# A change to a kernel

A Trainium2 kernel in raw Bass. Each change is traced through the code before it is run; then its result is given, and at the end why.

## The inputs

From the reference program:

~~~python
D_MODEL = 1024
BATCH = 1
SEQ = 256
DEPTH = 2
D_FF = 3 * D_MODEL
FFN_CONV = 3
N_BRANCH = 3
LRU_WIDTH = D_MODEL // 2
LRU_BLOCKS = 8
LRU_BLOCK_DIM = LRU_WIDTH // LRU_BLOCKS
LRU_CONV = 4
LRU_C = 8.0
DIFF_HEADS = 4
DIFF_HEAD_DIM = D_MODEL // 16
DIFF_WIDTH = DIFF_HEADS * 2 * DIFF_HEAD_DIM
ROT_DIM = DIFF_HEAD_DIM // 4
ROPE_THETA = 500000.0
Q_BLOCK = 128
RWKV_HEAD_DIM = 64
RWKV_WIDTH = D_MODEL // 2
RWKV_HEADS = RWKV_WIDTH // RWKV_HEAD_DIM
DECAY_LORA = 64
AAA_LORA = 64
GATE_LORA = 128
MV_LORA = 32
RWKV_COLS = 3 * RWKV_WIDTH + DECAY_LORA + AAA_LORA + GATE_LORA
NORM_EPS = 1e-6
SUBLN_EPS = 1e-5
GN_EPS = 64e-5
O_LX = N_BRANCH * D_MODEL
O_LY = O_LX + LRU_WIDTH
O_Q = O_LY + LRU_WIDTH
O_K = O_Q + DIFF_WIDTH
O_V = O_K + DIFF_WIDTH
O_RW = O_V + DIFF_WIDTH
IN_COLS = O_RW + RWKV_COLS
kernel_name = "hybrid_rglru_diffattn_rwkv7_adaln_block"
~~~

The reference program's inputs, by name, type and shape:

~~~text
x: float32 [1, 256, 1024]
c: float32 [1, 1024]
positions: int32 [1, 256]
w_mod: float32 [2, 1024, 6144]
b_mod: float32 [2, 6144]
norm1_g: float32 [2, 1024]
norm2_g: float32 [2, 1024]
final_g: float32 [1024]
w_in: float32 [2, 1024, 7424]
w_merge_a: float32 [2, 512, 1024]
w_merge_b: float32 [2, 512, 1024]
w_merge_c: float32 [2, 512, 1024]
w_out: float32 [2, 1024, 1024]
lru_conv_w: float32 [2, 4, 512]
lru_conv_b: float32 [2, 512]
lru_wa: float32 [2, 8, 64, 64]
lru_ba: float32 [2, 8, 64]
lru_wx: float32 [2, 8, 64, 64]
lru_bx: float32 [2, 8, 64]
lru_lambda: float32 [2, 512]
diff_lq1: float32 [2, 64]
diff_lk1: float32 [2, 64]
diff_lq2: float32 [2, 64]
diff_lk2: float32 [2, 64]
diff_subln_g: float32 [2, 128]
rwkv_mu: float32 [2, 1792]
rwkv_w0: float32 [2, 512]
rwkv_w2: float32 [2, 64, 512]
rwkv_a0: float32 [2, 512]
rwkv_a2: float32 [2, 64, 512]
rwkv_g2: float32 [2, 128, 512]
rwkv_kk: float32 [2, 512]
rwkv_ka: float32 [2, 512]
rwkv_rk: float32 [2, 8, 64]
rwkv_lnx_g: float32 [2, 512]
rwkv_lnx_b: float32 [2, 512]
rwkv_v0: float32 [1, 512]
rwkv_v1: float32 [1, 1024, 32]
rwkv_v2: float32 [1, 32, 512]
rwkv_vmu: float32 [1, 32]
ffn_up: float32 [2, 1024, 6144]
ffn_conv_w: float32 [2, 3, 6144]
ffn_conv_b: float32 [2, 6144]
ffn_down: float32 [2, 3072, 1024]
~~~

## The kernel

This version passes the check below. Parts that the changes do not touch are left out, as marked.

~~~python
import math
from contextlib import ExitStack
import numpy as np
import concourse.bass as bass
from concourse import mybir
ALU = mybir.AluOpType
ACT = mybir.ActivationFunctionType
F32 = mybir.dt.float32
F32R = mybir.dt.float32r
I32 = mybir.dt.int32
AX_X = mybir.AxisListType.X
P = 128
D = 1024
S = 256
L = 2
KT = D // P
W = 512
WT = W // P
FT = 3 * D // P
CH = 64
NCH = S // CH
RW, LR, AT, GA, MG, OU, UP, DN, PAIRS = 0, 7, 11, 17, 29, 35, 39, 63, 75
MLP = PAIRS - UP
FIRST = 16
SLOTS = 4
PAIR = 2048
_NAMES = [("n1g", 8), ("n2g", 8), ("bmod", 48), ("mu", 14), ("w0", 4), ("a0", 4), ("v0", 4), ("ba", 4), ("bx", 4),
          ("kk", 4), ("ka", 4), ("rk", 4), ("lng", 4), ("lnb", 4), ("vmu", 1), ("sub", 1), ("cw", 16), ("cb", 4),
          ("lam", 4), ("fw", 144), ("fb", 48), ("fg", 8), ("cc", 8)]
COL, NP = {}, 0
# ... lines 31 to 33 left out
(IDENT, BLOCKS, M_LOW, M_UP, M_UPI, M_L1, M_U1, M_U2, M_U4, M_U8, M_U16, M_U32, ROT) = range(13)
NMAT = 13
NEG0 = NMAT * P
RESET = NEG0 + 256
FREQ = RESET + 256
NC_ = FREQ + 1
WL, WG, WA, WX = 0, 512, 1024, 1536
SQ2PI = 2.0 * math.pi
MAGIC = 1.5 * 2.0 ** 23
# ... lines 43 to 45 left out
PI_IN = 3.1415925
EM05 = math.exp(-0.5)
def lambda_init(l):
    return 0.8 - 0.6 * math.exp(-0.3 * l)
def banks_of(g):
    l, k = divmod(g, PAIRS)
    if MG <= k < OU:
        return [(2 * (k - MG)) % 4, (2 * (k - MG) + 1) % 4]
    return [g % 4]
def _emptied():
    count, out = [0] * 4, []
    for g in range(L * PAIRS):
        out.append(list(count))
        if not DN <= g % PAIRS < PAIRS - 4:
            for b in banks_of(g):
                count[b] += 1
    return out
EMPTIED = _emptied()
FILL = [16] * 4 + [8] * 14
FILLED = np.cumsum(FILL) // 16
SCORES = [(0, 0, 0, 4), (0, 1, 0, 4), (1, 0, 0, 2), (1, 1, 0, 2), (1, 0, 2, 2), (1, 1, 2, 2)]
SCORE_BANK = [6, 7, 4, 5, 6, 7]
LEVELS = [M_U2, M_U4, M_U8, M_U16, M_U32]
def solve_steps():
    steps = [("ak", 0, 0, 4), ("ak", 1, 0, 5), ("n", 0, 0, 6), ("n", 1, 0, 7), ("nt", 0, 0, 4), ("nt", 1, 0, 5)]
    other = 6
    for v in range(len(LEVELS)):
        for kind in ("m", "x", "xt"):
            if kind == "xt" and v == len(LEVELS) - 1:
                continue
            for par in (0, 1):
                steps.append((kind, par, v, other + par))
            other = 10 - other
    return steps
STEPS = solve_steps()
NSTEP = len(STEPS)
def step_no(kind, par, v):
    return next(i for i, s in enumerate(STEPS) if s[:3] == (kind, par, v))
def trunk_kernel(nc, wmain, wmod, small, v1v2, params, consts, lqk, x_t, positions, y_t):
    ctx = ExitStack()
    with ctx:
        def sb(name, shape, dt=F32):
            return ctx.enter_context(nc.sbuf_tensor(name, shape, dt))
        def sem(name):
            return ctx.enter_context(nc.semaphore(name))
        X = sb("X", [P, KT, S])
        H = sb("H", [P, KT, S])
# ... lines 93 to 95 left out
        C = sb("C", [P, NC_])
        PR = sb("PR", [P, L, NP])
        PH = sb("PH", [P, L, 20])
        SW = sb("SW", [P, 2048])
        COS = sb("COS", [P, S])
        SIN = sb("SIN", [P, S])
        at_g = nc.sbuf_base
        G = sb("G", [P, FT, S])
        at_r = nc.sbuf_base
        R = sb("R", [P, 24, S])
        at_k = nc.sbuf_base + WT * S * 4
        ZS = sb("ZS", [P, 12, S])
        AB = sb("AB", [P, WT, S])
        KK = sb("KK", [P, WT, S])
        GG = sb("GG", [P, WT, S])
        BON = sb("BON", [P, WT, S])
        E = sb("E", [P, WT, S])
        WY = sb("WY", [P, 2, W])
        at_y = nc.sbuf_base
        YA = sb("YA", [P, WT, S])
        YB = sb("YB", [P, WT, S])
        at_tk = nc.sbuf_base
        TK = sb("TK", [P, 16, S])
        WH = nc.alloc_sbuf_tensor_at("WH", [P, 2, PAIR], F32R, offset=at_k)
        WLO = nc.alloc_sbuf_tensor_at("WLO", [P, 2, PAIR], F32R, offset=at_k + 16 * S * 4)
        HH = nc.alloc_sbuf_tensor_at("HH", [P, KT, S], F32R, offset=at_y)
        HL = nc.alloc_sbuf_tensor_at("HL", [P, KT, S], F32R, offset=at_tk + 8 * S * 4)
        GH = nc.alloc_sbuf_tensor_at("GH", [P, FT, S], F32R, offset=at_g)
        GL = nc.alloc_sbuf_tensor_at("GL", [P, FT, S], F32R, offset=at_r)
        RT = sb("RT", [P, S])
# ... lines 126 to 131 left out
        MIDS, GF, MX, LSUM = 24, 40, 52, 60
        FH = 68
        ps = ctx.enter_context(nc.psum_tensor("ps", [P, 8, 512], F32))
        V_, K_, R_ = ZS[:, 0:4, :], ZS[:, 4:8, :], ZS[:, 8:12, :]
        LD, CUM = G[:, 14:18, :], G[:, 18:22, :]
        V1 = G[:, 22, :].rearrange("p (k m) -> p k m", k=KT)
        V2 = YB[:, 0:2, :].rearrange("p a b -> p (a b)")
        ZX, XC, LRA, LRI = TK[:, 0:4, :], TK[:, 4:8, :], TK[:, 8:12, :], TK[:, 12:16, :]
        QK, VR = R[:, 0:8, :], R[:, 8:12, :]
        VF = R[:, 0:4, :]
        AVT = R[:, 12:16, :].rearrange("p a b -> p (a b)").rearrange("p (t w) -> p t w", t=2)
        S0 = R[:, 16:20, :].rearrange("p a b -> p (a b)").rearrange("p (c h k) -> p c h k", c=2, h=4)
        S1 = TK[:, 8:16, :].rearrange("p (c h) k -> p c h k", c=2)
        PT = R[:, 0:8, :].rearrange("p (t h) q -> p t h q", t=2)
        def tok(i):
            return TK[:, 4 * i:4 * i + 4, :].rearrange("p a b -> p (a b)").rearrange("p (t w) -> p t w", t=2)
        AT_, BT_, KT_, VT_ = tok(0), tok(1), tok(2), tok(3)
        def mats(a, b):
            return R[:, a:b, :].rearrange("p a b -> p (a b)").rearrange("p (g j s) -> p g j s", j=4, s=P)
        TTm, Nm, Tm, Mm = mats(0, 8), mats(8, 12), mats(12, 16), mats(16, 20)
# ... lines 152 to 155 left out
        GM = [ge[:, 0], ge[:, 1], ga[:, 0]]
        ST = ga[:, 1]
        UB = TK[:, 0:4, :].rearrange("p (u t) s -> p u t s", u=2)
        TP = TK[:, 4:6, :]
        def first_blocks(g):
            buf, i = ((G, g), (R, g - 3), (TK, g - 6))[(g >= 3) + (g >= 6)]
            return buf[:, 8 * i:8 * i + 8, :].rearrange("p (n a) b -> p n (a b)", n=2)
        def mat(i):
            return C[:, i * P:(i + 1) * P]
        def col(l, name, i=0, n=1):
            return PR[:, l, COL[name] + i:COL[name] + i + n]
        def flat(ap):
            return ap.rearrange("p a b -> p (a b)")
        def over(ap, n):
            return ap.unsqueeze(1).broadcast_to([ap.shape[0], n, ap.shape[1]])
        def along(ap, n):
            return ap.unsqueeze(2).broadcast_to([ap.shape[0], ap.shape[1], n])
        def quad(b):
            return ps[:, b, :].rearrange("p (j s) -> p j s", j=4)
        def half(ap, v, odd):
            s_ = 2 << v
            if len(ap.shape) == 2:
                return ap.rearrange("p (n two s) -> p n two s", two=2, s=s_)[:, :, odd, :]
            return ap.rearrange("p j (n two s) -> p j n two s", two=2, s=s_)[:, :, :, odd, :]
        def packed(b, v):
            return ps[:, b, 0:256].rearrange("p (j n s) -> p j n s", j=4, s=2 << v)
        def duo(b):
            return ps[:, b, :].rearrange("p (t s) -> p t s", t=2)
        s_w = [sem(f"pair_landed{i}") for i in range(SLOTS)]
        s_m = [sem(f"mod_block_landed{i}") for i in range(2)]
        s_first = [sem(f"first_mod_blocks_landed{i}") for i in range(8)]
        s_pr, s_x = sem("parameters_landed"), sem("x_landed")
        s_par, s_sw, s_v12 = sem("constants_landed"), sem("small_weights_landed"), sem("value_lora_landed")
        s_out = sem("output_written")
        pair_done = sem("pair_done")
# ... lines 191 to 196 left out
        step = sem("dve_step")
# ... lines 198 to 216 left out
        tk_mm, tk_ev = sem("operands_turned"), sem("operands_by_position")
        t_mm, t_ev, t_init, w1_mm, w1_ev = (sem("solve_products"), sem("solve_read"), sem("solve_begun"),
                                            sem("akv_summed"), sem("akv_ready"))
        zy_mm, zy_ev, rb_mm, rb_ev = sem("zy_summed"), sem("zy_ready"), sem("read_products"), sem("read_ready")
        gm_ready = sem("state_factors_ready")
        u_mm, u_ready, s_mm, st_ready, o_mm, o_ev = (sem("u_summed"), sem("u_ready"), sem("state_summed"),
                                                     sem("state_ready"), sem("out_summed"), sem("out_ready"))
        gn_mm, gn_c, gn_sq, gn_rt, yc_ready = (sem("norm_summed"), sem("centred"), sem("centred_squared"),
                                               sem("norm_rooted"), sem("yc_ready"))
        m_zeroed = sem("level_buffer_zeroed")
        gn_inv = sem("norm_inverse_root")
        mg_ready = sem("merged_ready")
        cv_step = sem("first_taps_done")
        u_begun, cv_done, gl_done, g_ready = sem("conv_begun"), sem("conv_done"), sem("gelu_done"), sem("hidden_split")
        hi_ready, lo_ready, half_done = sem("weights_high_ready"), sem("weights_low_ready"), sem("half_pair_done")
        hh_ready, hl_ready, g_prod, gh_ready = (sem("input_high_ready"), sem("input_low_ready"), sem("hidden_multiplied"),
                                                sem("hidden_high_ready"))
        n_step, n_astep = [0], [0]
        def tick(n):
            n[0] += 1
            return 1
# ... lines 238 to 248 left out
            def pair(g):
                if g >= PAIRS and g < PAIRS + SLOTS:
                    sp.wait_ge(lo_ready, 2 * (g - UP - SLOTS + 1))
                elif g >= SLOTS:
                    sp.wait_ge(pair_done, g - SLOTS + 1)
                sp.dma_start(ring[:, g % SLOTS, :], wmain[g]).then_inc(s_w[g % SLOTS], 16)
# ... lines 255 to 284 left out
        def _(pool):
            pool.memset(SW[:, WA:WA + 2 * W], 0.0).then_inc(bd_zero, 1)
            pool.memset(sm[:, ONE1:ONE1 + 1], 1.0).then_inc(bd_zero, 1)
            pool.memset(sm[:, EPS6:EPS6 + 1], 1e-6).then_inc(bd_zero, 1)
            pool.memset(sm[:, EPS5:EPS5 + 1], 1e-5).then_inc(bd_zero, 1)
            pool.memset(sm[:, EPSG:EPSG + 1], 64e-5).then_inc(bd_zero, 1)
            pool.memset(ones[:, :], 1.0).then_inc(bd_zero, 1)
            def mod_blocks(a, b):
                for n in range(a, b):
                    if n >= FIRST + 2:
                        pool.wait_ge(mod_used, n - 1)
                    pool.dma_start(mring[:, n % 2, :], wmod[n]).then_inc(s_m[n % 2], 16)
            for l in range(L):
                m0 = FIRST + 48 * l
                mod_blocks(m0 + 2 * l, m0 + 18)
                for tt in range(2):
                    base = NSTEP * (2 * l + tt)
                    if tt:
                        pool.wait_ge(t_mm, base)
                    else:
                        pool.wait_ge(yb_ready, 2 * (l + 1))
                    for par in range(2):
                        pool.memset(Ml[0][:, par], 0.0).then_inc(m_zeroed, 1)
                    for par in range(2):
                        pool.wait_ge(t_ev, base + step_no("n", par, 0) + 1)
                        if tt:
                            pool.wait_ge(t_mm, base + step_no("n", par, 0) + 1)
                        pool.tensor_tensor(Tm[:, par], Nm[:, par], over(mat(M_L1), 4), ALU.mult).then_inc(t_init, 1)
                        pool.wait_ge(t_init, 6 * (2 * l + tt) + 3 * par + 1)
                        pool.tensor_tensor(Tm[:, par], Tm[:, par], over(mat(IDENT), 4), ALU.add).then_inc(t_init, 1)
                        pool.wait_ge(t_ev, base + step_no("nt", par, 0) + 1)
                        pool.tensor_tensor(TTm[:, 2 * tt + par], TTm[:, 2 * tt + par], over(mat(IDENT), 4),
                                           ALU.add).then_inc(t_init, 1)
                    pool.wait_ge(w1_mm, 2 * l + tt + 1)
                    for par in range(2):
                        pool.memset(Ml[1][:, par], 0.0).then_inc(m_zeroed, 1)
                    for v in range(2, len(LEVELS) + 1):
                        if v < len(LEVELS):
                            for par in range(2):
                                pool.wait_ge(t_mm, base + step_no("xt", par, v - 2) + 1)
                                pool.memset(Ml[v % 2][:, par], 0.0).then_inc(m_zeroed, 1)
                        n = m0 + 14 + 8 * tt + 2 * v
                        if n < m0 + 32 or l == 0:
                            mod_blocks(n, n + 2)
                pool.wait_ge(zy_ev, 4 * (l + 1))
                pool.wait_ge(yb_ready, 2 * (l + 1))
                for c in range(3):
                    gf = sm[:, GF:GF + 12].rearrange("p (j c) -> p j c", c=3)[:, :, c]
                    pool.tensor_tensor(GM[c], along(gf, P), over(mat(BLOCKS), 4), ALU.mult).then_inc(gm_ready, 1)
                for n in range(8):
                    m = 2 * (n % 4)
                    br = 1 + n // 4
                    g = PAIRS * l + MG + 2 + n // 2
                    b = banks_of(g)[n % 2]
                    pool.wait_ge(bank_free[b], EMPTIED[g][b] + 1)
                    if n >= 4:
                        pool.wait_ge(mg_ready, 8 * l + n - 3)
                    pool.tensor_tensor(H[:, m:m + 2, :], H[:, m:m + 2, :], G[:, 8 * br + m:8 * br + m + 2, :],
                                       ALU.add).then_inc(mg_ready, 1)
# ... lines 344 to 346 left out
        def _(act):
            A = nc.scalar.activation
# ... lines 349 to 365 left out
            def shifts(n, u):
                for m in range(KT):
                    act.wait_ge(h_pre, 8 * n + m + 1)
                    if m == 0:
                        act.wait_ge(mod_ready, u + 1)
                    if n % 2:
                        if m == 0:
                            act.wait_ge(pair_done, PAIRS * (n // 2) + OU)
                        A(HH[:, m, :], H[:, m, :], ACT.Identity, bias=mod[:, u, m:m + 1]).then_inc(hh_ready, 1)
                    A(H[:, m, :], H[:, m, :], ACT.Identity, bias=mod[:, u, m:m + 1]).then_inc(h_ready, 1)
            def evac(l, k, out, func=ACT.Identity, scale=1.0):
                g = PAIRS * l + k
                act.wait_ge(pair_done, g + 1)
                return A(out, duo(g % 4), func, scale=scale).then_inc(bank_free[g % 4], 1)
            for l in range(L):
# ... lines 381 to 396 left out
                act.wait_ge(lora_t, 3 * l + 2)
                A(YA[:, 1, :], YA[:, 1, :], ACT.Copy, scale=0.5, bias=0.5).then_inc(lora_t, 1)
                evac(l, 3, G[:, 6:8, :])
                base = 10 * l
# ... lines 401 to 408 left out
                for b in range(2):
                    A(GG[:, 2 * b:2 * b + 2, :], duo(4 + b), ACT.Copy).then_inc(lora_act, 1)
                evac(l, 6, G[:, 12:14, :])
                if l:
                    act.wait_ge(zv_up, 1)
                    A(RT[0:32, :], ps[0:32, 6, 0:S], ACT.Copy).then_inc(zv_up, 1)
                    act.wait_ge(zv_up, 3)
                    for j in range(4):
# ... lines 417 to 450 left out
                for t in range(2):
                    act.wait_ge(avt_mm, 2 * l + t + 1)
                    A(AVT[:, t, :], ps[:, 4 + t, :], ACT.Copy).then_inc(avt_ev, 1)
                gates_out = [0]
                def gates(point):
                    done = int(FILLED[point]) if point < len(FILL) else 12
                    while gates_out[0] < done:
                        k = GA + gates_out[0]
                        g = PAIRS * l + k
                        act.wait_ge(pair_done, g + 1)
                        if k == GA:
                            act.wait_ge(feat, 4 * (l + 1))
                        A(G[:, 2 * (k - GA):2 * (k - GA) + 2, :], duo(g % 4), ACT.Tanh, scale=0.5).then_inc(bank_free[g % 4], 1)
                        gates_out[0] += 1
# ... lines 465 to 480 left out
                for n, (kt, qt) in enumerate(((0, 0), (0, 1), (1, 1))):
                    act.wait_ge(pt_mm, 3 * l + n + 1)
                    A(PT[:, kt, :, qt * P:(qt + 1) * P], quad(4 + n), ACT.Copy).then_inc(pt_ev, 1)
                gates(5)
                for n, b in enumerate((7, 4)):
                    act.wait_ge(ao_mm, 2 * l + n + 1)
                    A(E[:, 2 * n:2 * n + 2, :], duo(b), ACT.Square).then_inc(ao_sq, 1)
                for n in range(2):
                    act.wait_ge(as_mm, 2 * l + n + 1)
                    A(E[:, 2 * n:2 * n + 2, :], duo(5 + n), ACT.Ln, scale=1.0 / P, bias=sm[:, EPS5:EPS5 + 1]).then_inc(astep, tick(n_astep))
                for n in range(2):
                    act.wait_ge(astep, n_astep[0] - 1 + n)
                    A(E[:, 2 * n:2 * n + 2, :], E[:, 2 * n:2 * n + 2, :], ACT.Exp, scale=-0.5).then_inc(as_rt, 1)
                gates(6)
                for n in range(8):
                    act.wait_ge(tk_mm, 8 * l + n + 1)
                    if n == 0:
                        act.wait_ge(ya_ready, 4 * (l + 1))
                        act.wait_ge(pt_mm, 3 * (l + 1))
                    A(tok(n // 2)[:, n % 2, :], ps[:, 4 + n % 4, :], ACT.Copy).then_inc(tk_ev, 1)
                gates(7)
                for tt in range(2):
                    act.wait_ge(w1_mm, 2 * l + tt + 1)
                    A(WY[:, tt, :], ps[:, 6, :], ACT.Copy).then_inc(w1_ev, 1)
                    for v in range(5):
                        gates(8 + 5 * tt + v)
                for n in range(4):
                    act.wait_ge(zy_mm, 4 * l + n + 1)
                    if n < 2:
                        A(KK[:, :, n * P:(n + 1) * P], quad(4 + n), ACT.Copy).then_inc(zy_ev, 1)
                    else:
                        A(WY[:, n - 2, :], ps[:, 4 + n, :], ACT.Copy).then_inc(zy_ev, 1)
                gates(99)
                for tt in range(2):
                    act.wait_ge(o_mm, 2 * l + tt + 1)
                    A(AB[:, :, tt * P:(tt + 1) * P], quad(6 + tt), ACT.Copy).then_inc(o_ev, 1)
                act.wait_ge(gn_c, 2 * l + 2)
                A(E[:, :, :], AB[:, :, :], ACT.Square).then_inc(gn_sq, 1)
# ... lines 519 to 525 left out
                def high(i, n, early=False):
                    b = (g0 + n) % 4
                    act.wait_ge(s_w[b], i * 16 + 16 * ((g0 + n) // 4 + 1))
                    for h in range(2):
                        part = slice(h * D, h * D + D)
                        if early:
                            act.wait_ge(pair_done, PAIRS * l + OU)
                        elif h == 0:
                            act.wait_ge(half_done, i * 4 + (MLP * l + n - 1))
                        else:
                            act.wait_ge(pair_done, i * 4 + (g0 + n - 1))
                        A(WH[:, n % 2, part], ring[:, b, part], ACT.Copy).then_inc(hi_ready, 1)
                high(0, 0, True)
                high(0, 1, True)
                squares(2 * l + 1)
                shifts(2 * l + 1, 3 if l == 0 else 9)
                def begin(i, q, first=False):
                    b = (g0 + q) % 4
                    act.wait_ge(pair_done, i * 4 + (g0 + q + 1))
                    if not (first and q < 2):
                        act.wait_ge(g_prod, i * 4 + (FT * l + q - 1))
                    for t in range(2):
                        j = i * 4 + (q + FT * t)
                        A(UB[:, q % 2, t, :], duo(b)[:, t, :], ACT.Identity, scale=PR[:, l, bass.ds(j + (COL["fw"] + 96), 1)],
                          bias=PR[:, l, bass.ds(j + COL["fb"], 1)]).then_inc(u_begun, 1)
                def gelu(i, q):
                    act.wait_ge(cv_done, i * 4 + (FT * l + q + 1))
                    A(UB[:, q % 2, 0, :], UB[:, q % 2, 0, :], ACT.Gelu_apprx_tanh).then_inc(gl_done, 1)
                def hidden_high(i, q):
                    act.wait_ge(g_prod, i * 4 + (FT * l + q + 1))
                    A(GH[:, bass.ds(i * 4 + q, 1), :], TP[:, q % 2:q % 2 + 1, :], ACT.Copy).then_inc(gh_ready, 1)
                def act_tile(i, q, first=False):
                    high(i, q + 2)
                    begin(i, q, first)
                    if not (first and q < 1):
                        gelu(i, q - 1)
                    if not (first and q < 2):
                        hidden_high(i, q - 2)
# ... lines 564 to 578 left out
        def _(dve):
            V = nc.vector
            def after():
                dve.wait_ge(step, n_step[0])
# ... lines 583 to 656 left out
            def mod_vector(u):
                dve.wait_ge(mod_mm, u + 1)
                lay = 0 if u < 6 else 1
                V.tensor_tensor(mod[:, u, :], ps[:, 7, 0:8], col(lay, "bmod", 8 * (u % 6), 8), ALU.add).then_inc(mod_ready, 1)
            def mod_unit(u):
                for kt in range(8):
                    mod_block(8 * u + kt)
                mod_vector(u)
# ... lines 665 to 667 left out
            def mod_beside(n):
                for _ in range(n):
                    mod_block(beside[0])
                    beside[0] += 1
            def norm(n, gain, u):
                if u is None:
                    A_ = gain
                else:
                    dve.wait_ge(mod_ready, u + 1)
                    V.scalar_tensor_tensor(Acol[:, :], mod[:, u, :], 1.0, gain, ALU.add, ALU.mult).then_inc(step, tick(n_step))
                    A_ = Acol
                    after()
                dve.wait_ge(x_rt, n + 1)
                for m in range(KT):
                    V.scalar_tensor_tensor(H[:, m, :], X[:, m, :], A_[:, m:m + 1], RT[:, :], ALU.mult, ALU.mult).then_inc(h_pre, 1)
            def shift(src, dst, n, l, mu, out=None):
                V.tensor_tensor(dst[:, :, 1:S], src[:, :, 0:S - 1], src[:, :, 1:S], ALU.subtract).then_inc(step, tick(n_step))
                V.tensor_scalar(dst[:, :, 0:1], src[:, :, 0:1], -1.0, None, ALU.mult).then_inc(step, tick(n_step))
                after()
                for j in range(n):
                    i = V.scalar_tensor_tensor(dst[:, j, :], dst[:, j, :], col(l, "mu", mu + j), src[:, j, :], ALU.mult, ALU.add)
                    if out is None:
                        i.then_inc(step, tick(n_step))
                    else:
                        i.then_inc(out, 1)
            for l in range(L):
# ... lines 694 to 799 left out
                for b in range(4):
# ... lines 801 to 804 left out
                    qk = QK[:, 2 * b:2 * b + 2, :]
                    V.tensor_tensor(tmp, duo(4 + b), over(SIN[:, :], 2), ALU.mult).then_inc(rope_mul, 1)
                    V.tensor_tensor(qk, qk, over(COS[:, :], 2), ALU.mult).then_inc(step, tick(n_step))
                    after()
                    dve.wait_ge(rope_mul, 4 * l + b + 1)
                    V.tensor_tensor(qk, qk, tmp, ALU.add).then_inc(qk_ready, 1)
                def read_scores(tt):
                    sc = S0 if tt == 0 else S1
                    for n, (t, c, h0, nh) in enumerate(SCORES):
# ... lines 814 to 817 left out
                        if tt == 0:
                            V.tensor_tensor(sc[:, c], quad(b), over(C[:, NEG0 + P:NEG0 + 2 * P], 4), ALU.add).then_inc(sc_read, 1)
                        else:
                            V.tensor_tensor(sc[:, c, h0:h0 + 2, :], duo(b), over(C[:, NEG0:NEG0 + 2 * P], 2), ALU.add).then_inc(sc_read, 1)
                    dve.wait_ge(sc_read, 6 * l + (2 if tt == 0 else 6))
                    if tt:
# ... lines 824 to 873 left out
                for tt in range(2):
                    base = NSTEP * (2 * l + tt)
                    if tt:
                        mod_vector(6 * l + 4)
                    for n, (kind, par, v, b) in enumerate(STEPS):
                        dve.wait_ge(t_mm, base + n + 1)
                        if kind == "ak":
                            V.tensor_tensor(Mm[:, par], quad(b), over(mat(M_UP), 4), ALU.mult).then_inc(t_ev, 1)
                        elif kind == "n":
                            V.tensor_tensor(Nm[:, par], quad(b), over(mat(M_LOW), 4), ALU.mult).then_inc(t_ev, 1)
                        elif kind == "nt":
                            V.tensor_tensor(TTm[:, 2 * tt + par], quad(b), over(mat(M_U1), 4), ALU.mult).then_inc(t_ev, 1)
                        elif kind == "m":
                            dve.wait_ge(m_zeroed, 10 * (2 * l + tt) + 2 * v + par + 1)
                            mask = half(mat(LEVELS[v]), v, 1).unsqueeze(1)
                            V.tensor_tensor(half(Ml[v % 2][:, par], v, 1), packed(b, v),
                                            mask.broadcast_to([P, 4] + list(mask.shape[2:])), ALU.mult).then_inc(t_ev, 1)
                        elif kind == "x":
                            T_ = half(TTm[:, 2 * tt + par], v, 1)
                            V.tensor_tensor(T_, T_, packed(b, v), ALU.add).then_inc(t_ev, 1)
                            if par == 1 and v:
                                mod_beside(2)
                        else:
                            T_ = half(Tm[:, par], v, 0)
                            V.tensor_tensor(T_, T_, packed(b, v), ALU.add).then_inc(t_ev, 1)
                for n in range(8):
                    dst = (RKm if n % 2 == 0 else RBm)[:, n // 2]
                    dve.wait_ge(rb_mm, 8 * l + n + 1)
                    V.tensor_tensor(dst, quad(4 + n % 4), over(mat(M_UPI), 4), ALU.mult).then_inc(rb_ev, 1)
                for c in range(NCH):
                    tt, rows = c // 2, slice(64 * (c % 2), 64 * (c % 2) + 64)
# ... lines 905 to 907 left out
                    if c < NCH - 1:
                        dve.wait_ge(s_mm, 3 * l + c + 1)
                        dve.wait_ge(gm_ready, 3 * l + c + 1)
                        if c == 0:
                            V.tensor_tensor(ST, quad(5), GM[c], ALU.mult).then_inc(st_ready, 1)
                        else:
                            dve.wait_ge(st_ready, 3 * l + c)
                            V.tensor_tensor(ST, ST, quad(5), ALU.add).then_inc(step, tick(n_step))
                            after()
                            V.tensor_tensor(ST, ST, GM[c], ALU.mult).then_inc(st_ready, 1)
                def gated(p):
                    br, half = p // 2, p % 2
                    g = PAIRS * l + MG + p
                    dve.wait_ge(pair_done, g + 1)
                    for i, b in enumerate(banks_of(g)):
                        m = 4 * half + 2 * i
                        gate = G[:, 8 * br + m:8 * br + m + 2, :]
                        dst = H[:, m:m + 2, :] if br == 0 else gate
                        V.scalar_tensor_tensor(dst, gate, 1.0, duo(b), ALU.add, ALU.mult).then_inc(bank_free[b], 1)
# ... lines 927 to 951 left out
                def residuals(g0, scale):
                    for g in range(g0, g0 + 4):
                        dve.wait_ge(pair_done, g + 1)
                        for i in range(2):
                            m = 2 * (g - g0) + i
                            ins = V.scalar_tensor_tensor(X[:, m, :], duo(g % 4)[:, i, :], scale[:, m:m + 1], X[:, m, :],
                                                         ALU.mult, ALU.add)
                        ins.then_inc(bank_free[g % 4], 1)
                g0 = PAIRS * l + UP
                def low(i, n):
                    b = (g0 + n) % 4
                    for h in range(2):
                        part = slice(h * D, h * D + D)
                        dve.wait_ge(hi_ready, i * 8 + (2 * (MLP * l + n) + h + 1))
                        V.tensor_tensor(WLO[:, n % 2, part], ring[:, b, part], WH[:, n % 2, part].bitcast(F32),
                                        ALU.subtract).then_inc(lo_ready, 1)
# ... lines 968 to 975 left out
                def conv_read(i, q):
                    if q < 0:
                        return i + EMPTIED[g0 + q + 4][(g0 + q) % 4]
                    return i + (EMPTIED[g0 + q][(g0 + q) % 4] + 1)
                def taps(i, q):
                    b = (g0 + q) % 4
                    for d in (1, 2):
                        for t in range(2):
                            j = i * 4 + (q + FT * t)
                            dve.wait_ge(u_begun if d == 1 else cv_step, i * 8 + (2 * (FT * l + q) + (2 if d == 1 else 1 + t)))
                            ins = V.scalar_tensor_tensor(UB[:, q % 2, t, d:S], duo(b)[:, t, 0:S - d],
                                                         PR[:, l, bass.ds(j + (COL["fw"] + 48 * (2 - d)), 1)], UB[:, q % 2, t, d:S],
                                                         ALU.mult, ALU.add)
                            ins.then_inc(cv_step if d == 1 else (cv_done, bank_free[b])[t], 1)
                def product(i, q):
                    dve.wait_ge(gl_done, i * 4 + (FT * l + q + 1))
                    dve.wait_ge(bank_free[(g0 + q) % 4], conv_read(i, q))
                    V.tensor_tensor(TP[:, q % 2, :], UB[:, q % 2, 0, :], UB[:, q % 2, 1, :], ALU.mult).then_inc(g_prod, 1)
                def hidden_low(i, q):
                    dve.wait_ge(gh_ready, i * 4 + (FT * l + q + 1))
                    V.tensor_tensor(GL[:, bass.ds(i * 4 + q, 1), :], TP[:, q % 2:q % 2 + 1, :],
                                    GH[:, bass.ds(i * 4 + q, 1), :].bitcast(F32), ALU.subtract).then_inc(g_ready, 1)
                def up_tile(i, q, first=False):
                    low(i, q + 2)
                    taps(i, q)
                    if not (first and q < 2):
                        hidden_low(i, q - 2)
                    if not (first and q < 1):
                        product(i, q - 1)
# ... lines 1005 to 1030 left out
        def _(pe):
            MM = nc.tensor.matmul
            def mod_sum(u):
                pe.wait_ge(mod_used, 8 * (u + 1))
                if u:
                    pe.wait_ge(mod_ready, u)
                for j in range(KT):
                    i = MM(ps[:, 7, j:j + 1], macc[:, j * P:(j + 1) * P], sm[:, ONE1:ONE1 + 1], start=True, stop=True)
                i.then_inc(mod_mm, 1)
            def ones_sum(n):
                for m in range(KT):
                    pe.wait_ge(x_sq, 8 * n + m + 1)
                    i = MM(ps[:, 4, 0:S], ones[:, :], H[:, m, :], start=(m == 0), stop=(m == KT - 1))
                i.then_inc(x_ss, 1)
            def landed(g):
                pe.wait_ge(s_w[g % 4], 16 * (g // 4 + 1))
            def emptied(g, b):
                if EMPTIED[g][b]:
                    pe.wait_ge(bank_free[b], EMPTIED[g][b])
            def w_of(g, m, k, n=KT):
                return ring[:, g % 4, (m * n + k) * P:(m * n + k + 1) * P]
            def product(l, k, rhs, wait_h=None):
                g = PAIRS * l + k
                landed(g)
                emptied(g, g % 4)
                for m in range(2):
                    for i in range(KT):
                        if wait_h is not None and m == 0:
                            pe.wait_ge(h_ready, wait_h + i + 1)
                        last = MM(ps[:, g % 4, m * S:(m + 1) * S], w_of(g, m, i), rhs[:, i, :], start=(i == 0), stop=(i == KT - 1))
                last.then_inc(pair_done, 1)
            pe.wait_ge(bd_zero, 6)
            for l in range(L):
# ... lines 1064 to 1121 left out
                for k in range(AT, GA):
                    product(l, k, H)
                    b = k - AT - 1
                    if 0 <= b < 4:
# ... lines 1126 to 1129 left out
                        else:
                            pe.wait_ge(bon_ready, 2 * (l + 1))
                        MM(ps[:, 4 + b, :], mat(ROT), QK[:, 2 * b:2 * b + 2, :], start=True, stop=True).then_inc(rot_mm, 1)
                for i in range(2):
                    for h in range(2):
# ... lines 1135 to 1141 left out
                    g = PAIRS * l + AT + 4 + t
                    pe.wait_ge(bank_free[g % 4], EMPTIED[g][g % 4] + 1)
                for t in range(2):
                    pe.wait_ge(lr_act, 8 * l + 2 * t + 2)
                    for j in range(4):
                        last = nc.tensor.transpose(ps[:, 4 + t, j * P:(j + 1) * P], VR[:, j, t * P:(t + 1) * P], mat(IDENT))
                    last.then_inc(avt_mm, 1)
                filled = [0]
                def fill(point):
                    n = FILL[point] if point < len(FILL) else 192 - filled[0]
                    for _ in range(n):
                        k, r = divmod(filled[0], 16)
                        m, i = divmod(r, 8)
                        g = PAIRS * l + GA + k
                        if r == 0:
                            landed(g)
                            emptied(g, g % 4)
                        last = MM(ps[:, g % 4, m * S:(m + 1) * S], w_of(g, m, i), H[:, i, :], start=(i == 0), stop=(i == KT - 1))
                        if r == 15:
                            last.then_inc(pair_done, 1)
                        filled[0] += 1
                def scores(n):
                    t, c, h0, nh = SCORES[n]
                    rows = slice(64 * c, 64 * c + 64)
                    nk = P * (t + 1)
                    for i in range(nh):
                        h = h0 + i
                        last = MM(ps[:, SCORE_BANK[n], i * nk:(i + 1) * nk], QK[rows, h, t * P:(t + 1) * P], QK[rows, 4 + h, 0:nk],
                                  start=True, stop=True)
                    last.then_inc(sc_mm, 1)
# ... lines 1172 to 1221 left out
                for tt in range(2):
                    base = NSTEP * (2 * l + tt)
                    cols = slice(tt * P, (tt + 1) * P)
                    if tt:
                        pe.wait_ge(t_ev, base)
                        mod_sum(6 * l + 4)
                    for n, (kind, par, v, b) in enumerate(STEPS):
                        rows = slice(64 * par, 64 * par + 64)
                        t_ = 2 * tt + par
                        if kind in ("ak", "n", "nt"):
                            if kind != "nt":
                                if tt == 0:
                                    pe.wait_ge(tk_ev, 8 * l + 8)
                                else:
                                    pe.wait_ge(t_ev, base)
                            else:
                                pe.wait_ge(t_ev, base + par + 1)
                            if tt and (kind, par) == ("n", 1):
                                pe.wait_ge(mod_ready, 6 * l + 5)
                            a, bb = {"ak": (K_, KK), "n": (KK, AB), "nt": (AB, KK)}[kind]
                            for j in range(4):
                                last = MM(quad(b)[:, j, :], a[rows, j, cols], bb[rows, j, cols], start=True, stop=True)
                        elif kind == "m":
                            if v == 0:
                                pe.wait_ge(t_init, 6 * (2 * l + tt) + 3 * par + 3)
                                pe.wait_ge(w1_ev, 2 * l + tt + 1)
                            else:
                                pe.wait_ge(t_ev, base + step_no("x", par, v - 1) + 1)
                            for j in range(4):
                                last = MM(ps[:, b, j * 64:(j + 1) * 64], Nm[:, par, j, :], half(TTm[:, t_, j, :], v, 1), start=True, stop=True)
                        elif kind == "x":
                            pe.wait_ge(t_ev, base + step_no("m", par, v) + 1)
                            if v:
                                pe.wait_ge(t_ev, base + step_no("xt", par, v - 1) + 1)
                            for j in range(4):
                                last = MM(ps[:, b, j * 64:(j + 1) * 64], Tm[:, par, j, :], half(Ml[v % 2][:, par, j, :], v, 1),
                                          start=True, stop=True)
                        else:
                            for j in range(4):
                                last = MM(ps[:, b, j * 64:(j + 1) * 64], Ml[v % 2][:, par, j, :], half(Tm[:, par, j, :], v, 0),
                                          start=True, stop=True)
                        last.then_inc(t_mm, 1)
                        if n == 5:
                            pe.wait_ge(t_ev, base + 4)
                            for j in range(4):
                                for p2 in range(2):
                                    h = 2 * j + p2
                                    last = MM(ps[:, 6, h * 64:(h + 1) * 64], Mm[:, p2, j, :], VT_[:, tt, h * 64:(h + 1) * 64],
                                              start=True, stop=True)
                            last.then_inc(w1_mm, 1)
                        if kind == "x" and par == 1:
                            fill(8 + 5 * tt + v)
                pe.wait_ge(t_ev, NSTEP * 2 * (l + 1))
                for tt in range(2):
                    for j in range(4):
                        for p2 in range(2):
                            h = 2 * j + p2
                            last = MM(quad(4 + tt)[64 * p2:64 * p2 + 64, j, :], AT_[:, tt, h * 64:(h + 1) * 64], TTm[:, 2 * tt + p2, j, :],
                                      start=True, stop=True)
                    last.then_inc(zy_mm, 1)
                for tt in range(2):
# ... lines 1283 to 1300 left out
                def read_part(tt, m, tokm, first):
                    for j in range(4):
                        for p2 in range(2):
                            h = 2 * j + p2
                            last = MM(quad(6 + tt)[64 * p2:64 * p2 + 64, j, :], tokm[:, tt, h * 64:(h + 1) * 64], m[:, 2 * tt + p2, j, :],
                                      start=(first and j == 0), stop=False, skip_group_check=True)
                    return last
# ... lines 1308 to 1336 left out
                def merge(p, y):
                    g = PAIRS * l + MG + p
                    landed(g)
                    for i, b in enumerate(banks_of(g)):
                        emptied(g, b)
                        for m in (2 * i, 2 * i + 1):
                            for k in range(4):
                                last = MM(ps[:, b, (m % 2) * S:(m % 2 + 1) * S], w_of(g, m, k, 4), y[:, k, :], start=(k == 0), stop=(k == 3))
                    last.then_inc(pair_done, 1)
                pe.wait_ge(ya_ready, 4 * (l + 1))
                merge(0, YA)
                for b in range(2):
                    pe.wait_ge(o_ev, 2 * (l + 1))
                    MM(ps[:, 4 + b, :], mat(BLOCKS), AB[:, 2 * b:2 * b + 2, :], start=True, stop=True).then_inc(gn_mm, 1)
                merge(1, YA)
                pe.wait_ge(yb_ready, 2 * (l + 1))
# ... lines 1353 to 1355 left out
                for b in range(2):
                    MM(ps[:, 6 + b, :], mat(BLOCKS), E[:, 2 * b:2 * b + 2, :], start=True, stop=True).then_inc(gn_mm, 1)
                pe.wait_ge(gn_rt, 2 * (l + 1))
                mod_sum(6 * l + 5)
# ... lines 1360 to 1367 left out
                def passes(out, n, m, k, high, low, start, stop):
                    at = slice((m * KT + k) * P, (m * KT + k + 1) * P)
                    MM(out, WH[:, n % 2, at], high, start=start, stop=False, skip_group_check=True)
                    MM(out, WH[:, n % 2, at], low, start=False, stop=False, skip_group_check=True)
                    return MM(out, WLO[:, n % 2, at], high, start=False, stop=stop, skip_group_check=True)
                def up(i, q, first=False):
                    g = g0 + q
                    b = g % 4
                    pe.wait_ge(bank_free[b], i + EMPTIED[g][b])
                    for m in range(2):
                        pe.wait_ge(lo_ready, i * 8 + (2 * (MLP * l + q) + m + 1))
                        for k in range(KT):
                            if first and q == 0 and m == 0:
                                pe.wait_ge(hl_ready, KT * l + k + 1)
                            last = passes(ps[:, b, m * S:(m + 1) * S], q, m, k, HH[:, k, :], HL[:, k, :], k == 0, k == KT - 1)
                        last.then_inc((half_done, pair_done)[m], 1)
# ... lines 1384 to 1413 left out
def kernel(x, c, positions, w_mod, b_mod, norm1_g, norm2_g, final_g, w_in, w_merge_a, w_merge_b, w_merge_c, w_out,
# ... lines 1415 to 1420 left out
    def blocks(w):
        return w.reshape(w.shape[0] // P, P, w.shape[1] // P, P).transpose(2, 0, 1, 3)
    def pairs(b):
        return b.reshape(-1, 16, P, P).transpose(0, 2, 1, 3).reshape(-1, P, PAIR)
    def tiles(v):
        return v.reshape(-1, P).T
# ... lines 1427 to 1444 left out
        def bd(w):
            return w.reshape(4, 2, 64, 64).transpose(1, 2, 0, 3).reshape(P, 256)
# ... lines 1447 to 1462 left out
    def level(s):
        return (i // (2 * s) == j // (2 * s)) & (i // s % 2 == 0) & (j // s % 2 == 1)
# ... lines 1465 to 1483 left out
    args = [nc.dram_tensor(f"{n}_dram", a.shape, mybir.dt.from_np(a.dtype), kind="ExternalInput").ap() for n, a in arrays.items()]
    args.append(nc.dram_tensor("y_dram", (P, KT, S), F32, kind="ExternalOutput").ap())
# ... lines 1486 to 1490 left out
~~~

## The check

Each version is built for the chip and then run in the instruction-level simulator with its race detector on. The run must end, and the outputs must be finite and agree with the reference within bounds. A version can fail by a data race, a semaphore race, a deadlock, NaN or inf, wrong values, a read of memory that it has not written, or a refusal by the build. The simulator fills memory that was never written with NaN and refuses most reads of bytes that still belong to an earlier tile.

## Change 1, to the kernel above

~~~diff
--- before.py
+++ after.py
@@ -173,12 +173,12 @@
         def quad(b):
             return ps[:, b, :].rearrange("p (j s) -> p j s", j=4)
         def half(ap, v, odd):
-            s_ = 2 << v
+            s_ = 1 << (v + 1)
             if len(ap.shape) == 2:
                 return ap.rearrange("p (n two s) -> p n two s", two=2, s=s_)[:, :, odd, :]
             return ap.rearrange("p j (n two s) -> p j n two s", two=2, s=s_)[:, :, :, odd, :]
         def packed(b, v):
-            return ps[:, b, 0:256].rearrange("p (j n s) -> p j n s", j=4, s=2 << v)
+            return ps[:, b, 0:256].rearrange("p (j n s) -> p j n s", j=4, s=1 << (v + 1))
         def duo(b):
             return ps[:, b, :].rearrange("p (t s) -> p t s", t=2)
         s_w = [sem(f"pair_landed{i}") for i in range(SLOTS)]
@@ -223,6 +223,7 @@
                                                      sem("state_ready"), sem("out_summed"), sem("out_ready"))
         gn_mm, gn_c, gn_sq, gn_rt, yc_ready = (sem("norm_summed"), sem("centred"), sem("centred_squared"),
                                                sem("norm_rooted"), sem("yc_ready"))
+        i_ready = sem("identities_ready")
         m_zeroed = sem("level_buffer_zeroed")
         gn_inv = sem("norm_inverse_root")
         mg_ready = sem("merged_ready")
@@ -305,16 +306,6 @@
                         pool.wait_ge(yb_ready, 2 * (l + 1))
                     for par in range(2):
                         pool.memset(Ml[0][:, par], 0.0).then_inc(m_zeroed, 1)
-                    for par in range(2):
-                        pool.wait_ge(t_ev, base + step_no("n", par, 0) + 1)
-                        if tt:
-                            pool.wait_ge(t_mm, base + step_no("n", par, 0) + 1)
-                        pool.tensor_tensor(Tm[:, par], Nm[:, par], over(mat(M_L1), 4), ALU.mult).then_inc(t_init, 1)
-                        pool.wait_ge(t_init, 6 * (2 * l + tt) + 3 * par + 1)
-                        pool.tensor_tensor(Tm[:, par], Tm[:, par], over(mat(IDENT), 4), ALU.add).then_inc(t_init, 1)
-                        pool.wait_ge(t_ev, base + step_no("nt", par, 0) + 1)
-                        pool.tensor_tensor(TTm[:, 2 * tt + par], TTm[:, 2 * tt + par], over(mat(IDENT), 4),
-                                           ALU.add).then_inc(t_init, 1)
                     pool.wait_ge(w1_mm, 2 * l + tt + 1)
                     for par in range(2):
                         pool.memset(Ml[1][:, par], 0.0).then_inc(m_zeroed, 1)
@@ -491,6 +482,8 @@
                 for n in range(2):
                     act.wait_ge(astep, n_astep[0] - 1 + n)
                     A(E[:, 2 * n:2 * n + 2, :], E[:, 2 * n:2 * n + 2, :], ACT.Exp, scale=-0.5).then_inc(as_rt, 1)
+                A(TTm[:, :].rearrange("p g j s -> p (g j) s"), over(mat(IDENT), 16), ACT.Copy).then_inc(i_ready, 1)
+                A(Tm.rearrange("p g j s -> p (g j) s"), over(mat(IDENT), 8), ACT.Copy).then_inc(i_ready, 1)
                 gates(6)
                 for n in range(8):
                     act.wait_ge(tk_mm, 8 * l + n + 1)
@@ -500,6 +493,9 @@
                     A(tok(n // 2)[:, n % 2, :], ps[:, 4 + n % 4, :], ACT.Copy).then_inc(tk_ev, 1)
                 gates(7)
                 for tt in range(2):
+                    if tt:
+                        act.wait_ge(t_mm, NSTEP * (2 * l + 1))
+                        A(Tm.rearrange("p g j s -> p (g j) s"), over(mat(IDENT), 8), ACT.Copy).then_inc(i_ready, 1)
                     act.wait_ge(w1_mm, 2 * l + tt + 1)
                     A(WY[:, tt, :], ps[:, 6, :], ACT.Copy).then_inc(w1_ev, 1)
                     for v in range(5):
@@ -882,7 +878,25 @@
                         elif kind == "n":
                             V.tensor_tensor(Nm[:, par], quad(b), over(mat(M_LOW), 4), ALU.mult).then_inc(t_ev, 1)
                         elif kind == "nt":
-                            V.tensor_tensor(TTm[:, 2 * tt + par], quad(b), over(mat(M_U1), 4), ALU.mult).then_inc(t_ev, 1)
+                            def masked(n, src, m, odd, done, inc):
+                                mask = half(mat(m), -1, odd).unsqueeze(1)
+                                V.tensor_tensor(E[:, n, :].rearrange("p (j n s) -> p j n s", j=4, s=1), half(src, -1, odd),
+                                                mask.broadcast_to([P, 4] + list(mask.shape[2:])), ALU.mult).then_inc(done, inc)
+                            masked(par, quad(b), M_U1, 1, t_ev, 1)
+                            if par:
+                                for p2 in range(2):
+                                    dve.wait_ge(t_ev, base + step_no("n", p2, 0) + 1)
+                                    masked(2 + p2, Nm[:, p2], M_L1, 0, step, tick(n_step))
+                                dve.wait_ge(i_ready, 3 * l + 2 + tt)
+                                for p2 in range(2):
+                                    for n2, T_, odd in ((p2, TTm[:, 2 * tt + p2], 1), (2 + p2, Tm[:, p2], 0)):
+                                        T_ = half(T_, -1, odd)
+                                        if n2 < 2:
+                                            dve.wait_ge(t_ev, base + n + p2)
+                                        else:
+                                            dve.wait_ge(step, n_step[0] - 1 + p2)
+                                        V.tensor_tensor(T_, T_, E[:, n2, :].rearrange("p (j n s) -> p j n s", j=4, s=1),
+                                                        ALU.add).then_inc(t_init, 1)
                         elif kind == "m":
                             dve.wait_ge(m_zeroed, 10 * (2 * l + tt) + 2 * v + par + 1)
                             mask = half(mat(LEVELS[v]), v, 1).unsqueeze(1)
@@ -1148,7 +1162,8 @@
                     last.then_inc(avt_mm, 1)
                 filled = [0]
                 def fill(point):
-                    n = FILL[point] if point < len(FILL) else 192 - filled[0]
+                    fill_some(FILL[point] if point < len(FILL) else 192 - filled[0])
+                def fill_some(n):
                     for _ in range(n):
                         k, r = divmod(filled[0], 16)
                         m, i = divmod(r, 8)
@@ -1243,7 +1258,7 @@
                                 last = MM(quad(b)[:, j, :], a[rows, j, cols], bb[rows, j, cols], start=True, stop=True)
                         elif kind == "m":
                             if v == 0:
-                                pe.wait_ge(t_init, 6 * (2 * l + tt) + 3 * par + 3)
+                                pe.wait_ge(t_init, 4 * (2 * l + tt) + 2 * par + 2)
                                 pe.wait_ge(w1_ev, 2 * l + tt + 1)
                             else:
                                 pe.wait_ge(t_ev, base + step_no("x", par, v - 1) + 1)
@@ -1269,8 +1284,9 @@
                                     last = MM(ps[:, 6, h * 64:(h + 1) * 64], Mm[:, p2, j, :], VT_[:, tt, h * 64:(h + 1) * 64],
                                               start=True, stop=True)
                             last.then_inc(w1_mm, 1)
-                        if kind == "x" and par == 1:
-                            fill(8 + 5 * tt + v)
+                        if kind in ("m", "x", "xt") and par == 1:
+                            share = {"m": 3, "x": 3, "xt": 2}[kind] if v < len(LEVELS) - 1 else 4
+                            fill_some(share)
                 pe.wait_ge(t_ev, NSTEP * 2 * (l + 1))
                 for tt in range(2):
                     for j in range(4):
~~~

### Trace

1. The diff, hunk by hunk.
- `half`, `packed`: `2 << v` becomes `1 << (v + 1)`.
- New semaphore `i_ready`.
- Pool loses the block that built `Tm` and added the identity to `TTm` (`t_init`, 6 per `tt`).
- ACT gains two identity copies after the `as_rt` loop, into `TTm` (R[0:8]) and `Tm` (R[12:16]).
- ACT gains one `Tm` copy at `tt == 1`, behind `t_mm`.
- The DVE "nt" step now masks into E and adds into `TTm` and `Tm`, with `t_init` 4 per `tt`.
- PE splits out `fill_some`, changes its `t_init` wait, and spreads the fill over "m", "x" and "xt".

2. Shapes. For v = 0..4 the two shift forms agree (2, 4, 8, 16, 32); v = -1 gives 1. `half(quad(b), -1, odd)` is [P,4,64,1], at columns 2n+odd. The mask goes from [P,64,1] through `unsqueeze(1)` and broadcast to [P,4,64,1]. `E[:, n, :]` has 256 columns = 4·64·1, and n runs over 0..3 while E has WT = 4 slots. All operands start at partition 0, and only `quad(b)` is in PSUM, so each VectorE instruction has at most one PSUM input. ACT's `over(mat(IDENT), 16)` is [P,16,128]; `TTm` has 4·4 = 16 blocks of 128 and `Tm` 2·4 = 8. Shapes and operands are legal.

3. Do the half-column adds give the old values? Old: `TTm = quad*M_U1 + I`, `Tm = Nm*M_L1 + I`. `level(s)` keeps i//s even and j//s odd, so for s = 1 its nonzeros lie in odd columns. By its name M_U1 is that mask and M_L1 its transpose, with even columns. The mask assignments are not printed, but the later levels use the same convention: "x" writes `half(TTm, v, 1)` and "xt" `half(Tm, v, 0)`. All remaining columns are plain identity. The arithmetic matches.

4. Does ACT's first `TTm` copy overwrite live data? R[0:8] holds QK, then PT. ACT has already waited `act.wait_ge(ao_mm, 2 * l + n + 1)` for n = 0, 1, so both attention products (banks 7 and 4) are complete. The score matmuls that read QK precede them on PE, and the Trainium skill says matmuls complete in program order. ACT's own PT writes fed those products, so these are ordered too. R[12:16] holds AVT, whose reader is the same product. Part of DVE's attention code (824-873) is not printed; nothing printed reads R[0:8] or R[12:16] after `ao_mm`. Settled on the printed lines.

5. Can `TTm[2:4]` survive from the first copy until `tt == 1`? `Ml` and `Mm` must coexist with `TTm[2:4]` during `tt == 1`, so they cannot occupy those bytes; Nm is R[8:12]. No printed line between writes R[4:8].

6. Second `Tm` copy: `act.wait_ge(t_mm, NSTEP * (2 * l + 1))`. For l = 0 that means all `tt == 0` matmuls, the last Tm reader ("x", v = 4) included. DVE's last Tm update is "xt" v = 3; the "x" v = 4 matmuls wait `t_ev` at `step_no("xt", par, 3) + 1`, so it too is finished. DVE touches Tm in `tt == 1` only after `i_ready` reaches 3l+3. For l = 0 the values are 2 then 3; for l = 1, 5 then 6. ACT makes exactly three increments per layer, in queue order.

7. DVE "nt" by hand, l = 0, tt = 0, base = 0. At n = 4, par 0: E[0] is written and `t_ev` becomes 5. At n = 5, par 1: E[1] is written, `t_ev` 6. Nm waits are 3 and 4 (`step_no("n")` = 2, 3). Two `step` ticks follow. Then p2 = 0 waits `t_ev` 5 and `step` N-1; p2 = 1 waits `t_ev` 6 and `step` N. Each E slot therefore has its own read-after-write wait, which the skill requires even on one Vector queue. The parameter `n` of `masked` does not disturb the loop's n = 5.

8. `t_init` order: TTm[0], Tm[0], TTm[1], Tm[1], counts 1..4. PE waits `4*(2l+tt) + 2*par + 2`: 2 for par 0, 4 for par 1; the last set (l = 1, tt = 1) is 14 and 16. One engine increments, so counts have one meaning. The printed Pool waits on `t_init` left with the removed block.

9. Is E free? The attention section fills all of E and uses it up to the `as_rt` consumers. ACT then waits `ya_ready`, before the `tk_ev` copies; PE waits `tk_ev` 8l+8 before "ak"; DVE waits `t_mm`. The consumer of `as_rt` itself is unprinted; YB is its natural output, signalled by `yb_ready`. In `tt == 1`, E's rewrite follows the `tt == 0` reads through `t_init`, PE "m" and `t_mm`. ACT's later `Square` into E stands behind `o_mm` and `gn_c`.

10. Does anything miss an ordering that the removed Pool waits gave? The `Ml[0]` memset is before them. The `Ml[1]` memset waits `w1_mm`, which follows PE's `t_ev` base+4, and in `tt == 1` Pool also waited `t_mm` base. Later memsets wait on "xt" v-2. `m_zeroed` still counts 2 + 2 + 6 = 10. PE's reuse of bank 6 in "m" v = 0 has `w1_ev`; bank 7 has `t_ev` base+4; "x" on banks 4 and 5 waits the later "m" read, hence after both "nt" reads.

11. Fill counts. For v < 4: 3 + 3 + 2 = 8; for v = 4: 4 + 4 = 8. So 40 per `tt`, equal to five FILL entries of 8. At the end of each v the total matches `FILLED`, on which ACT's `gates` relies. Fill uses banks 0-3 and the solve 4-7. `last.then_inc(t_mm, 1)` comes before the fill, and `fill_some` keeps its own `last`.

12. Could ACT's new wait close a cycle? ACT reaches it after gates(12), needing 8 pairs; PE has issued 64 + 4·8 + 40 = 136 fills by the end of `tt == 0`, 8.5 pairs. Pair 8, starting at fill 128, needs its bank from pair 4, freed by gates(5). Within `tt == 0` PE needs from ACT only `w1_ev`, issued before those gates. In `tt == 1`, DVE waits for ACT's copy, which needs only finished `tt == 0` work; ACT's `w1_mm` wait follows the copy. No loop appears.

13. Weighing: no fault was found. The riskiest access is ACT's early identity copy over PT and AVT, closed by the `ao_mm` waits ahead of it; next is DVE's use of E, closed through `yb_ready`, `tk_ev` and `t_mm`. Doubt remains only over unprinted lines. The forecast is a pass.

Verdict before the run: it passes the check (chance of passing: 88 in 100).

### Result

The version passed the check.

## Why change 1 passed

A near version failed with a data race:

~~~text
RaceCondition: Single-core race (core 0)
READ(R) without proper synchronization with prior op WRITE(R) which is DVE instruction #217, but this READ is only synchronized with DVE instructions through #216.
Prior Instruction I-2320 : DVE TensorTensor wait:S[solve_products]>=3 out=[dt.float32@R_set+2048:[[6144, 128], [1, 512]]] in=[dt.float32@ps_set+3072:[[4096, 128], [1, 512]], dt.float32@C_set+256:[[2177, 128], [0, 4], [1, 128]]] op=AluOpType.mult  update:S[solve_read]++1
[cut]
~~~

From that version to this one:

~~~diff
--- before.py
+++ after.py
@@ -886,4 +886,5 @@
                             if par:
                                 for p2 in range(2):
+                                    dve.wait_ge(t_ev, base + step_no("n", p2, 0) + 1)
                                     masked(2 + p2, Nm[:, p2], M_L1, 0, step, tick(n_step))
                                 dve.wait_ge(i_ready, 3 * l + 2 + tt)
~~~

`Nm[:, 0]` is written and read by VectorE itself. In "n", par 0, `V.tensor_tensor(Nm[:, par], ...)` writes it and raises `t_ev` to base+3; the second "nt" step reads it back through `masked(2 + p2, Nm[:, p2], M_L1, 0, step, tick(n_step))`. The line that holds is `dve.wait_ge(t_ev, base + step_no("n", p2, 0) + 1)`: base+3 for p2 = 0, base+4 for p2 = 1.

The near version lacks that line. Its message names the prior write: `R_set+2048` is R[8:12], which is `Nm`, par 0; `C_set+256` is block 2, `M_LOW`; `solve_products>=3` is step 2. The reader is cut from the message; it is likely the p2 = 0 `masked` call.

Its only cover would be the `t_mm` wait, but PE's "nt" par 1 waits `pe.wait_ge(t_ev, base + par + 1)`, only base+2. That covers the second "ak" and agrees with "only synchronized with DVE instructions through #216".

The rule, from the Trainium skill's page "VectorE: DVE Perf Modes": VectorE program order does not make a same-engine read-after-write safe. That page also says one intervening VectorE op removed the stale read on trn2; here several intervene, so damage on a chip is doubtful (not run).

The trace in hindsight. The forecast was right. Step 7 decided it: "Nm waits are 3 and 4" is correct, though it did not say why PE's `t_ev` wait of base+2 left them necessary, and step 13 ranked other accesses as riskier.

Step 12 is false in "PE needs from ACT only `w1_ev`": PE also waits `tk_ev` 8l+8 at "ak" and "n", and the fill's banks wait `bank_free`, raised by ACT's gates. Both come earlier in ACT's queue, so no cycle follows.

Step 4 (AVT's reader), step 5 (where `Ml` lies), step 3 (mask assignments) and step 9 (YB as output) rested on left-out lines or inference. The pass shows that no fault came of them in the checker; it does not show the left-out lines themselves.

To carry over. When a change makes VectorE read back a tile that it wrote some steps earlier, find the semaphore value that covers that write: an incoming wait on another engine may cover only an older VectorE instruction.
